# Transformer block with gated recurrence, three-group attention and gated feed-forward network

A Trainium2 kernel in Tile, and a series of changes to it. Each change is traced through the code, then its result is given.

The kernel normalises 1024 tokens of width 1024 and runs value, recurrence, attention and feed-forward stages, most of its large products as seven-product block multiplications. Each operand of these is split into a float32r high part and a low remainder, and `mm3` adds three Tensor-engine products per term in PSUM. Scalar and Vector make most of the splits and sums, GpSimd prepares weight sums and stores, and `load` issues fetches from the sync queue, each behind the previous one by `issue_after`. Tiles come from pools whose tags rotate over a fixed number of slots, and results pass between stages through DRAM tiles. The framework derives semaphores from the reads and writes it traces, while `issue_after` adds pure ordering edges on one engine.

## The inputs

The reference program's inputs, by name, type and shape:

~~~text
x: float32 [1, 1024, 1024]
positions: int32 [1, 1024]
pre_mix_norm: float32 [1, 1024]
w_in: float32 [1, 1024, 8704]
conv_w: float32 [1, 4, 1024]
conv_b: float32 [1, 1024]
w_rg: float32 [1, 16, 64, 64]
b_rg: float32 [1, 1024]
w_ig: float32 [1, 16, 64, 64]
b_ig: float32 [1, 1024]
lru_lambda: float32 [1, 1024]
w_lru_proj: float32 [1, 1024, 1024]
w_attn_proj: float32 [1, 512, 1024]
w_out: float32 [1, 1024, 1024]
post_mix_norm: float32 [1, 1024]
pre_ffn_norm: float32 [1, 1024]
w_ffn_gate: float32 [1, 1024, 2816]
w_ffn_up: float32 [1, 1024, 2816]
w_ffn_down: float32 [1, 2816, 1024]
post_ffn_norm: float32 [1, 1024]
~~~

## The kernel

This version passes the check below. Parts that the changes do not touch are left out, as marked.

~~~python
import math
from contextlib import ExitStack, contextmanager
import concourse.bass as bass
import concourse.tile as tile
from concourse import mybir
from concourse._compat import with_exitstack
F32 = mybir.dt.float32
F32R = mybir.dt.float32r
I32 = mybir.dt.int32
AF = mybir.ActivationFunctionType
OP = mybir.AluOpType
PSUM = bass.MemoryType.PSUM
DRAM = bass.MemoryType.DRAM
S = 1024
D = 1024
KT = D // 128
NT = S // 128
NH = 4
NG = 3
DFF = 2816
NF = DFF // 128
EPS = 1e-6
NEG = -1e30
LRU_C = 8.0
QSCALE = 128 ** -0.5
WARM = 16
PRE = 4
# ... lines 28 to 30 left out
HB = (0, 1, 10, 19)
STEPS = tuple((s.split()[0], int(s.split()[1])) for s in "s0 0,e0 2,s1 2,e1 3,st 3,s2 3,e2 5,w2 6,mg 5,w1 6,v0 7,m0 8,a0 8,a1 8,w0 10,a2 11,a3 12,a4 14,a5 14".split(","))
STEPS0 = tuple((s.split()[0], int(s.split()[1])) for s in "s0 -3,e0 -3,s1 -2,e1 -2,st 0,s2 -1,e2 -1,mg 1,w2 1,w1 1,m0 4,w0 5,v0 -1,a0 4,a1 4,a2 5,a3 8,a4 8,a5 8".split(","))
EP0 = 178
EARLYA = ((188, (-3,)),)
EARLYW = ((185, 0), (189, 1))
UT = 2
EARLYP = {6: (0,), 7: (1,)}
ORDER = [(s[0], int(s[1])) for s in "t6 h1 p2 p3 x5 h0 t7 x6 x4 h2 x7 h3".split()]
# ... lines 40 to 43 left out
V_CB, V_BR, V_BI, V_LAM, V_CW, V_GP, V_END = 0, 8, 16, 24, 32, 64, 72
C_ID, C_M, C_M2, C_INV, C_SGN, C_END = 0, 128, 384, 512, 513, 514
def two_pi_parts():
    import numpy as np
    c1 = np.floor(2 * np.pi * 2 ** 9) / 2 ** 9
    c2 = np.floor((2 * np.pi - c1) * 2 ** 22) / 2 ** 22
    c3 = 2 * np.pi - c1 - c2
    return float(c1), float(c2), float(c3)
@with_exitstack
def block(ctx, tc, a, out):
    nc = tc.nc
    V, A, G, T = nc.vector, nc.scalar, nc.gpsimd, nc.tensor
    const = ctx.enter_context(tc.tile_pool(name="const", bufs=1))
    sm = ctx.enter_context(tc.tile_pool(name="sm", bufs=2))
    wctx = ExitStack()
    wp = wctx.enter_context(tc.tile_pool(name="wp", bufs=3, reuse_waits="tile"))
    vctx = ExitStack()
    vp = vctx.enter_context(tc.tile_pool(name="vp", bufs=2, reuse_waits="tile"))
    xctx = ExitStack()
    xf = xctx.enter_context(tc.tile_pool(name="xf", bufs=1, reuse_waits="tile"))
    rctx = ExitStack()
    w0p = rctx.enter_context(tc.tile_pool(name="w0p", bufs=2, reuse_waits="tile"))
    sctx = ExitStack()
    sp = sctx.enter_context(tc.tile_pool(name="sp", bufs=1, reuse_waits="tile"))
    bp = None
    hctx = ExitStack()
    hp = hctx.enter_context(tc.tile_pool(name="hp", bufs=4, side="right", reuse_waits="tile"))
    pp = ctx.enter_context(tc.tile_pool(name="pp", bufs=8, space=PSUM))
    dp = ctx.enter_context(tc.tile_pool(name="dp", bufs=1, space=DRAM))
    def b4(name, dt=F32, shape=(128, 1024)):
        return bp.tile(list(shape), dt, name=name, tag="b4")
    def ps(name="ps"):
        return pp.tile([128, 512], F32, name=name, tag="ps")
    def f(t):
        return t.bitcast(F32)
    def split(src, hi, lo, he=None, le=None):
        if he is G:
            G.tensor_scalar(hi, src, 1.0, 0.0, op0=OP.mult, op1=OP.add)
        else:
            A.activation(hi, src, AF.Copy)
        (le or V).tensor_sub(lo, src, f(hi))
    last_ld = [None]
    def load(dst, src):
        if last_ld[0] is None:
            last_ld[0] = nc.sync.dma_start(dst, src)
        else:
            with tc.issue_after(last_ld[0].ins):
                last_ld[0] = nc.sync.dma_start(dst, src)
    def wraw(name="wraw", shape=(128, 1024)):
        return wp.tile(list(shape), F32, name=name, tag="wraw", bufs=2)
    def load_split(src, hi, lo, he=None, le=None, raw=None):
        raw = raw or wraw()
        load(raw, src)
        split(raw, hi, lo, he, le)
    def wunit(src, n=1024, he=None, le=None, raw=None):
        hi = wp.tile([128, n], F32R, name="whi", tag="whi")
        lo = wp.tile([128, n], F32R, name="wlo", tag="wlo")
        load_split(src, hi, lo, he, le, raw and raw("wr"))
        return hi, lo
    def h_tiles(name):
        ts = [hp.tile([128, 4, 1024], F32R, name=f"{name}{u}", tag="h16") for u in range(2)]
        return ts, [ts[k // 4][:, k % 4, :] for k in range(KT)]
    def mm3(o, terms, first=True, last=True):
        n = len(terms)
        for i, (lh, ll, rh, rl) in enumerate(terms):
            T.matmul(o, lh, rh, start=(first and i == 0), stop=False)
            T.matmul(o, lh, rl, start=False, stop=False)
            T.matmul(o, ll, rh, start=False, stop=(last and i == n - 1))
    def gain_bc(ap, name, eng=None, mk=None):
        t = (mk or b4)(name)
        (eng.dma_start if eng else load)(t, bass.AP(tensor=ap.tensor, offset=ap.offset, ap=[[0, 128], [1, D]]))
        return t
    warm = sm.tile([128, 1], F32, name="warm", bufs=1)
    V.memset(warm, 1.0)
    A.activation(warm, warm, AF.Sqrt)
    epsc = sp.tile([128, 1], F32, name="epsc")
    V.memset(epsc, EPS)
    gneg, gpos = (sp.tile([128, 8], F32, name=n) for n in ("gneg", "gpos"))
    wz = sp.tile([128, 640], F32R, name="wz")
    V.memset(f(wz), 0.0)
    ones = sp.tile([128, 128], F32, name="ones")
    V.memset(ones, 1.0)
    pw = ps("pw")
    def keep_warm(n):
        for i in range(n):
            T.matmul(pw, wz[:, 0:128], wz[:, 128:640], start=True, stop=True)
    keep_warm(WARM)
    A.dma_start(gpos, a["vecs"][:, V_GP:V_END])
    cst = const.tile([128, C_END], F32, name="cst")
    A.dma_start(cst, a["consts"])
    vec = const.tile([128, V_GP], F32, name="vec")
# ... lines 135 to 138 left out
    def vcol(base, i):
        return vec[:, base + i:base + i + 1]
# ... lines 141 to 143 left out
    def rstd_of(ss):
        v = sm.tile([128, 1], F32, name="rv", bufs=4)
        V.tensor_scalar(v, ss, 1.0 / D, EPS, op0=OP.mult, op1=OP.add)
        s = sm.tile([128, 1], F32, name="rs", bufs=4)
        last_act[0] = A.activation(s, v, AF.Sqrt)
        r = sm.tile([128, 1], F32, name="rr", bufs=4)
        V.reciprocal(r, s)
        q = sm.tile([128, 1], F32, name="rq", bufs=4)
        V.scalar_tensor_tensor(q, r, v, r, op0=OP.mult, op1=OP.mult)
        V.tensor_scalar(q, q, -0.5, 1.5, op0=OP.mult, op1=OP.add)
        o = sm.tile([128, 1], F32, name="ro", bufs=4)
        last_dve[0] = V.tensor_mul(o, r, q)
        return o
    def norm_rows(src, gain, xn=None):
        if xn is None:
            xn = b4("xn")
        ss = sm.tile([128, 1], F32, name="ss", bufs=4)
# ... lines 161 to 163 left out
    def nat(t, g):
        if g == 0:
            return t
        if g == 1:
            return t.rearrange("p (n i r) -> p n r i", n=2, r=4)
        return t.rearrange("p (m j) -> p j m", j=8)
    def srt(t, g):
        if g == 0:
            return t
        if g == 1:
            return t.rearrange("p (n r i) -> p n r i", n=2, r=4)
        return t.rearrange("p (j m) -> p j m", j=8)
    def half_in(p, g):
        if g == 0:
            return p
        if g == 1:
            return p.rearrange("p (i r) -> p r i", r=4)
        return p.rearrange("p (m j) -> p j m", j=8)
    def half_out(t, g, u):
        if g < 2:
            v = t[:, 512 * u:512 * u + 512]
            return v if g == 0 else v.rearrange("p (r i) -> p r i", r=4)
        return t.rearrange("p (j m) -> p j m", j=8)[:, :, 64 * u:64 * u + 64]
    def w_terms(w, k_, xh, xl, u, base=0):
        wh, wl = w
        c = slice(512 * u, 512 * u + 512)
        return [(wh[:, base + 128 * k:base + 128 * k + 128], wl[:, base + 128 * k:base + 128 * k + 128],
                 xh[k][:, c], xl[k][:, c]) for k in range(k_)]
    class Quad:
        pool = up = X = None
        P1B, W4 = 2, 1
        NAMES = dict(P1="b11", P2="b21", P6="t2", P7="t3", P5="t1", P3="b22", P4="t4")
        w = None
        def __init__(self, src, out, start=None, done=None):
            self.src, self.out, self.start, self.done = src, out, start, done
        def unit(self, src, names):
            hi = wp.tile([128, 1024], F32R, name="whi", tag="whi")
            lo = wp.tile([128, 1024], F32R, name="wlo", tag="wlo")
            split(src, hi, lo)
            for s, n in enumerate(names):
                c = slice(512 * s, 512 * s + 512)
                self.w[n] = hi[:, c], lo[:, c]
        def raw(self, s, name=None):
            if name:
                raw = Quad.pool.tile([128, 1024], F32, name=name)
            else:
                raw = wp.tile([128, 1024], F32, name="wraw", tag="wraw", bufs=2)
            load(raw, self.src[s])
            return raw
        def pre(self, name=None):
            self.w = {}
            self.unit(self.raw(0, name), ("P1", "P2"))
        def prep(self):
            r0, r1 = self.raw(0), self.raw(1)
            lo_, hi_ = slice(0, 512), slice(512, 1024)
            sa = Quad.pool.tile([128, 1024], F32, name="sa")
            sb = Quad.pool.tile([128, 1024], F32, name="sb")
            G.tensor_add(sb[:, lo_], r1[:, lo_], r1[:, hi_])
            G.tensor_sub(sa[:, lo_], sb[:, lo_], r0[:, lo_])
            G.tensor_sub(sa[:, hi_], r0[:, lo_], r1[:, lo_])
            G.tensor_sub(sb[:, hi_], r0[:, hi_], sa[:, lo_])
            if self.w is None:
                self.w = {}
                self.unit(r0, ("P1", "P2"))
            self.unit(sa, ("P6", "P7"))
            self.unit(sb, ("P5", "P3"))
            h4 = Quad.pool.tile([128, 512], F32R, name="w4h", bufs=Quad.W4)
            l4 = Quad.pool.tile([128, 512], F32R, name="w4l")
            split(r1[:, hi_], h4, l4)
            self.w["P4"] = h4, l4
        def mm(self, p):
# ... lines 235 to 240 left out
        def start_mm(self):
            self.b = self.mm("P1"), self.mm("P2")
        def keep(self):
            self.p1 = Quad.pool.tile([128, 512], F32, name="p1", bufs=Quad.P1B)
            A.activation(self.p1, self.b[0], AF.Copy)
        def head(self):
            self.start_mm()
            self.keep()
        def first(self):
            if self.start:
                self.start()
            self.out(0, 0, self.b[1], self.p1)
        def body(self):
            def plus(bank, x):
                y = Quad.up.tile([128, 512], F32, name="uw", bufs=3)
                V.tensor_add(y, bank, x)
                return y
            u2 = plus(self.mm("P6"), self.p1)
            yield
            w = plus(self.mm("P5"), u2)
            yield
            self.out(0, 1, self.mm("P3"), w)
            yield
            bank = self.mm("P7")
            self.out(1, 1, bank, w)
            v = plus(bank, u2)
            yield
            self.out(1, 0, self.mm("P4"), v)
            if self.done:
                self.done()
            yield
    def run_quads(quads, pre, tick=None):
        quads[0].prep()
        for j in range(pre):
            quads[j].first()
        for j, q in enumerate(quads):
            if j + 1 < len(quads):
                quads[j + 1].prep()
            for _ in q.body():
                if tick:
                    tick()
            if pre <= j + 1 < len(quads):
                quads[j + 1].head()
                if tick:
                    tick()
                quads[j + 1].first()
                if tick:
                    tick()
    rtd = dp.tile([NG, 2, 16, S], F32, name="rtd")
    lv = const.tile([128, 6, 8], F32, name="lv")
# ... lines 291 to 308 left out
    VT = {}
    vd = dp.tile([2, NG, S, 256], F32, name="vd")
    def v_block(pr, g, u):
        if g == 0:
            return vd[pr, g, 512 * u:512 * u + 512].rearrange("(p t) n -> p t n", t=4)
        if g == 1:
            return vd[pr, g, 512 * u:512 * u + 512].rearrange("(i r) n -> i r n", r=4)
        return vd[pr, g].rearrange("(i r) n -> i r n", r=8)[:, 4 * u:4 * u + 4]
    hth, hTh = h_tiles("hth")
    htl, hTl = h_tiles("htl")
    LO, HI = slice(0, 512), slice(512, 1024)
    def xq(name, shape=(128, 1024)):
        return xf.tile(list(shape), F32, name=name, tag="x", bufs=10)
    X = [xq("x", (128, 2, 512)) for _ in range(10)]
    xt = dict(zip(((1, 2), (1, 3), (2, 0), (2, 1), (0, 0), (0, 1), (1, 0), (1, 1), (0, 2), (0, 3)), X))
    x2 = [xt[2, j] for j in range(2)]
    def pair(ts, j, h):
        return ts[j // 2][:, 2 * (j % 2):2 * (j % 2) + 2, 512 * h:512 * h + 512]
    def x_load(h, j):
        load(xt[h, j], a["xT"][256 * j:256 * j + 256, 512 * h:512 * h + 512].rearrange("(k p) n -> p k n", p=128))
    W0, R0, XN = [], [], []
    def w0_load(j):
        R0.append(wraw() if j < 2 else w0p.tile([128, 1024], F32, name="w0r", tag="w0r"))
        load(R0[j], a["w_v0"][j])
    def w0_split(j):
        if j < 3:
            hi = wp.tile([128, 1024], F32R, name="whi", tag="whi")
            lo = wp.tile([128, 1024], F32R, name="wlo", tag="wlo")
        else:
            hi = sp.tile([128, 1024], F32R, name="w0h")
            lo = sp.tile([128, 1024], F32R, name="w0l")
        for k, c in enumerate((LO, HI)):
            gk = gpos[:, 2 * j + k:2 * j + k + 1]
            G.tensor_scalar(hi[:, c], R0[j][:, c], gk, 1.0, op0=OP.mult, op1=OP.mult)
            last_dve[0] = V.scalar_tensor_tensor(lo[:, c], R0[j][:, c], gk, f(hi[:, c]), op0=OP.mult, op1=OP.subtract)
        W0.append([t.rearrange("p (k n) -> p k n", n=512) for t in (hi, lo)])
    def put(h, j):
        hi = pair(hth, j, h)
        last_act[0] = A.activation(hi, xt[h, j], AF.Copy)
        last_dve[0] = V.tensor_sub(pair(htl, j, h), xt[h, j], f(hi))
    def row_load(t):
        XN.append(sp.tile([128, 1024], F32, name="xn", bufs=4))
        load(XN[t], a["x"][128 * t:128 * t + 128, :])
    def squares(t, ss):
        sq = sp.tile([128, 1024], F32, name="sq")
        last_act[0] = A.activation(sq, XN[t], AF.Square, accum_out=ss[:, t % 4:t % 4 + 1])
    def rates(ss):
        s = sp.tile([128, 4], F32, name="rs4", bufs=2)
        last_act[0] = A.activation(s, ss, AF.Sqrt, bias=epsc, scale=1.0 / D)
        r = sp.tile([128, 4], F32, name="rr4", bufs=2)
        V.reciprocal(r, s)
        e = sp.tile([128, 4], F32, name="re4", bufs=2)
# ... lines 361 to 364 left out
        dg = sp.tile([128, 4, 128], F32, name="dg")
        for t in range(4):
            last_dve[0] = V.tensor_scalar(dg[:, t], ident, e[:, t:t + 1], None, op0=OP.mult)
        rb = ps("prb")
        last_rb[0] = T.matmul(rb, ones, dg.rearrange("p t n -> p (t n)"), start=True, stop=True)
        return r, rb
    def normed(h, j, rb):
        for k in range(2):
            x = xt[h, j][:, k]
            V.scalar_tensor_tensor(x, x, gneg[:, 2 * j + k:2 * j + k + 1], rb, op0=OP.mult, op1=OP.mult)
    def v0_mm(bk, h, j):
        def mm(k, t, i):
            c = slice(512 * h + 128 * t, 512 * h + 128 * t + 128)
            x, w = ((hTh, 0), (hTh, 1), (hTl, 0))[i]
            T.matmul(bk[t], x[k][:, c], W0[j][w][:, k % 2], start=(k == 0 and i == 0), stop=(k == KT - 1 and i == 2))
        if j == 0 and h == 0:
            for i in range(3):
                for k in range(2):
                    for t in range(4):
                        mm(k, t, i)
        else:
            for k in range(2 * j, 2 * j + 2):
                for t in range(4):
                    for i in range(3):
                        mm(k, t, i)
    def v0_out(bk, h, r):
        vs = sp.tile([128, 4, 512], F32, name="vs0")
        for t in range(4):
            A.activation(vs[:, t, :], bk[t], AF.Copy, scale=r[:, t:t + 1])
        for pr in range(2):
            G.dma_start(v_block(pr, 0, h), vs[:, :, 256 * pr:256 * pr + 256])
    def x_diffs(j):
        b11, b12, b21, b22 = (xt[h, 2 * u + j] for u in range(2) for h in range(2))
        V.tensor_sub(b11, b12, b11)
        V.tensor_sub(x2[j], b22, b11)
        V.tensor_sub(b21, b21, x2[j])
        V.tensor_sub(b12, b22, b12)
    for j in range(4):
        x_load(0, j)
        w0_load(j)
# ... lines 405 to 414 left out
    ss = [sp.tile([128, 4], F32, name=f"ss{h}") for h in range(2)]
    for j in range(4):
        if j == 0:
            w0_split(j)
            with tc.issue_after(last_dve[0].ins):
                put(0, j)
        else:
            with tc.issue_after(last_dve[0].ins):
                put(0, j)
                w0_split(j)
        if j < 3:
            v0_mm(bk0, 0, j)
    for t in range(4):
        squares(t, ss[0])
    r0, rb = rates(ss[0])
    with tc.issue_after(last_rb[0].ins):
        v0_mm(bk0, 0, 3)
    for j in range(2):
        put(1, j)
    for t in range(4, NT):
        squares(t, ss[1])
    with tc.issue_after(last_act[0].ins):
        for j in range(2, 4):
            put(1, j)
    for j in range(4):
        normed(0, j, rb)
    bk1 = [ps("pv") for _ in range(4)]
    v0_mm(bk1, 1, 0)
    r1, rb = rates(ss[1])
    with tc.issue_after(last_act[0].ins):
        v0_out(bk0, 0, r0)
    with tc.issue_after(last_rb[0].ins):
        v0_mm(bk1, 1, 1)
    v0_mm(bk1, 1, 2)
    v0_mm(bk1, 1, 3)
    with tc.issue_after(last_dve[0].ins):
        for j in range(4):
            normed(1, j, rb)
        for j in range(4):
            put(0, j)
    v0_out(bk1, 1, r1)
    sctx.close()
    tctx = ExitStack()
    tp = tctx.enter_context(tc.tile_pool(name="tp1", bufs=1, side="right", reuse_waits="tile"))
    X1 = {n: [tp.tile([128, 4, 512], F32R, name=f"{n}{s}1") for s in "hl"] for n in ("t1", "t3", "t4")}
    X1["b11"] = hth[0][:, :, LO], htl[0][:, :, LO]
    X1["t2"] = hth[0][:, :, HI], htl[0][:, :, HI]
    X1["b21"] = hth[1][:, :, LO], htl[1][:, :, LO]
    X1["b22"] = hth[1][:, :, HI], htl[1][:, :, HI]
    def x_split(n, src):
        for j in range(2):
            c = slice(2 * j, 2 * j + 2)
            A.activation(X1[n][0][:, c], src[j], AF.Copy)
            V.tensor_sub(X1[n][1][:, c], src[j], f(X1[n][0][:, c]))
    def x_sums(t, fl, x2c, X, names):
        c0 = slice(128 * t - 512, 128 * t - 384)
        c1 = slice(128 * t, 128 * t + 128)
        b11, b12 = fl[0][:, :, c0], fl[0][:, :, c1]
        b21, b22 = fl[1][:, :, c0], fl[1][:, :, c1]
        def put(n, src):
            if n in names:
                hi, lo = X[n][0][:, :, c0], X[n][1][:, :, c0]
                A.activation(hi, src, AF.Copy)
                V.tensor_sub(lo, src, f(hi))
        def diff(o, p, q):
            G.tensor_sub(o, p, q)
            return o
        put("t1", diff(b11, b12, b11))
        put("t2", diff(x2c, b22, b11))
        put("t4", diff(b21, b21, x2c))
        put("t3", diff(b12, b22, b12))
        put("b22", b22)
    def rope_tables():
        whole = [xq("rot") for _ in range(3)]
        pos_i, ang, nn, nh, tmp = (whole[i // 2][:, 384 * (i % 2):384 * (i % 2) + 384] for i in range(5))
        pos_i = pos_i.bitcast(I32)
        pos = a["positions"]
        A.dma_start(pos_i.rearrange("p (g n) -> p g n", g=NG),
                    bass.AP(tensor=pos.tensor, offset=pos.offset, ap=[[384, 8], [0, 16], [1, 384]]))
        V.tensor_copy(ang, pos_i)
        c1, c2, c3 = two_pi_parts()
        MAGIC = 1.5 * 2 ** 23
        V.tensor_scalar(ang, ang, cst[:, C_INV:C_INV + 1], None, op0=OP.mult)
        V.tensor_scalar(nn, ang, 1.0 / (2 * math.pi), MAGIC, op0=OP.mult, op1=OP.add)
        V.tensor_scalar(nn, nn, -MAGIC, None, op0=OP.add)
        V.tensor_scalar(nh, nn, 2.0 ** -11, MAGIC, op0=OP.mult, op1=OP.add)
        V.tensor_scalar(nh, nh, -MAGIC, 2.0 ** 11, op0=OP.add, op1=OP.mult)
        V.tensor_sub(tmp, nn, nh)
        for cc, parts in ((c1, (nh, tmp)), (c2, (nh, tmp)), (c3, (nn,))):
            for part in parts:
                V.scalar_tensor_tensor(ang, part, -cc, ang, op0=OP.mult, op1=OP.add)
        V.tensor_scalar(ang, ang, -math.pi, math.pi, op0=OP.max, op1=OP.min)
        V.scalar_tensor_tensor(tmp, ang, -1.0, ang, op0=OP.mult, op1=OP.min)
        V.tensor_scalar(tmp, tmp, math.pi / 2, None, op0=OP.add)
        A.activation(nn, ang, AF.Sin)
        A.activation(nh, tmp, AF.Sin)
        for s, src in ((0, nh), (1, nn)):
            for g in range(NG):
                G.dma_start(rtd[g, s].rearrange("f (b n) -> b f n", b=8), src[:, 128 * g:128 * g + 128])
    def v_mm(w, n):
        wh, wl = (t.rearrange("p (k n) -> p k n", n=256) for t in w)
        xh, xl = X1[n]
        bk = [ps("pv") for _ in range(2)]
        for q in range(4):
            mm3(bk[q // 2][:, 256 * (q % 2):256 * (q % 2) + 256],
                [(xh[:, k, 128 * q:128 * q + 128], xl[:, k, 128 * q:128 * q + 128], wh[:, k, :], wl[:, k, :])
                     for k in range(4)])
        return bk
    def v_split(src):
        hi = wp.tile([128, 1024], F32R, name="whi", tag="whi")
        lo = wp.tile([128, 1024], F32R, name="wlo", tag="wlo")
        A.activation(hi, src, AF.Copy)
        last_dve[0] = V.tensor_sub(lo, src, f(hi))
        return hi, lo
    def v_start(g):
        return [v_mm(wunit(a["w_v"][0, g - 1, u]), n) for u, n in enumerate(("b11", "b21"))]
    def v_raw(g):
        r = [None] * 5
        for n in (2, 3, 0, 4, 1):
            if g == 1:
                r[n] = xq("vr")
            elif n in (2, 3):
                r[n] = w0p.tile([128, 1024], F32, name="vr", tag="w0r")
            elif n == 1:
                r[n] = xq("vr")
            else:
                r[n] = wraw()
            if n < 4:
                load(r[n], a["w_v"][n // 2, g - 1, n % 2])
        return r
    def v_sums(r):
        a11, a12, a21, a22, s3 = r
        V.tensor_sub(s3, a11, a21)
        V.tensor_add(a21, a21, a22)
        V.tensor_sub(a11, a21, a11)
        last_dve[0] = V.tensor_sub(a12, a12, a11)
    def v_quad(g, b, nxt, r, late=()):
        def add2(name, bk, x, y=None):
            if y is None:
                y = xq(name)
            for n, c in enumerate((LO, HI)):
                V.tensor_add(y[:, c], bk[n], x[:, c])
            return y
        def out(pr, u, bk, x):
            t = vp.tile([128, 4, 256], F32, name="vs")
            add2(None, bk, x, t.rearrange("p q n -> p (q n)"))
            G.dma_start(vd[pr, g, 512 * u:512 * u + 512].rearrange("(q p) n -> p q n", p=128), t)
        a11, a12, a21, a22, s3 = r
        p1 = xq("vp1")
        for n, c in enumerate((LO, HI)):
            A.activation(p1[:, c], b[0][n], AF.Copy)
        out(0, 0, b[1], p1)
        late = list(late)
        def split_and(src):
            w = v_split(src)
            if late:
                late.pop(0)()
            return w
        u2 = add2("vu", v_mm(split_and(a11), "t2"), p1)
        w = add2("vw", v_mm(split_and(a21), "t1"), u2)
        out(0, 1, v_mm(split_and(a12), "b22"), w)
        bk = v_mm(v_split(s3), "t3")
        out(1, 1, bk, w)
        v = add2("vw", bk, u2)
        b2 = v_mm(v_split(a22), "t4")
        if nxt:
            nb = v_start(nxt)
        out(1, 0, b2, v)
        return nb if nxt else None
    b = v_start(2)
    r = v_raw(2)
    v_sums(r)
    x_diffs(0)
    x_diffs(1)
    x_split("t2", x2)
    put(1, 2)
    put(1, 3)
    def x_late(n, x):
        def go():
            with tc.issue_after(last_dve[0].ins):
                x_split(n, x)
        return go
    b = v_quad(2, b, 1, r, (x_late("t1", [xt[0, 0], xt[0, 1]]), x_late("t3", [xt[1, 0], xt[1, 1]]),
                            x_late("t4", [xt[0, 2], xt[0, 3]])))
    r = v_raw(1)
    v_sums(r)
    v_quad(1, b, None, r)
    rope_tables()
    kinds = {n: dp.tile([8, 128, S], F32, name=n + "d") for n in ("xr", "gr", "gl", "ga")}
    qkd = dp.tile([NG, NH, 2, 128, S], F32, name="qkd")
    ld = dp.tile([8, 128, S], F32, name="ld")
    def proj(w0, w1, fn, dst, g=0):
        def start():
            q.fb = [op1.tile([128, 1024], F32, name="fb", bufs=3) for _ in range(2)]
        def out(n, u, bank, add):
            t = q.fb[n]
            o = half_out(t, g, u)
            V.tensor_add(o, half_in(bank, g), half_in(add, g))
            if fn is not None:
                A.activation(o, o, fn)
        def done():
            for n in range(2):
                G.dma_start(dst[n], q.fb[n])
        q = Quad((w0, w1), out, start, done)
        return q
    def wpair(name, fn, i):
        k = {"xr": "w_xr", "gr": "w_gr", "gl": "w_g", "ga": "w_g"}[name]
        b = 2 * i + (8 if name == "ga" else 0)
        return proj(a[k][b], a[k][b + 1], fn, kinds[name][2 * i:2 * i + 2])
    q1 = []
    for i in range(4):
        q1 += [wpair("gr", AF.Gelu_apprx_tanh, i), wpair("xr", None, i)]
    for g in range(NG):
        for h in range(NH):
            q1.append(proj(a["w_q"][4 * g + h], a["w_k"][4 * g + h], None, qkd[g, h], g))
    for n in ("gl", "ga"):
        q1 += [wpair(n, AF.Sigmoid, i) for i in range(4)]
    Quad.X = X1
    def b2(name, dt=F32, shape=(128, 512)):
        return lp.tile(list(shape), dt, name=name, tag="b2")
    LW = {}
    def lru_a(cb, u):
        w = LW[cb, u] = {}
        xr = b2("xr_", F32, (128, 515))
        if u == 0:
            V.memset(xr[:, 0:3], 0.0)
            load(xr[:, 3:515], kinds["xr"][cb, :, 0:512])
        else:
            load(xr, kinds["xr"][cb, :, 509:1024])
        if u == 0:
# ... lines 645 to 656 left out
    def lru_b(cb, u):
# ... lines 658 to 678 left out
        if u == 0:
            c = LW[cb, "c"] = sm.tile([128, 1], F32, name="carry", bufs=4)
# ... lines 681 to 683 left out
    RT = {}
# ... lines 685 to 703 left out
    def late_rates():
        with tc.issue_after(last_dve[0].ins):
            decay_rates()
# ... lines 707 to 715 left out
    clock = [0]
    def tick():
        clock[0] += 1
        for fn, args in todo.pop(clock[0], ()):
            fn(*args)
# ... lines 721 to 728 left out
    ap = actx.enter_context(tc.tile_pool(name="ap", bufs=2, reuse_waits="tile"))
    lp = lctx.enter_context(tc.tile_pool(name="lp", bufs=B2, reuse_waits="tile"))
    op1 = fctx.enter_context(tc.tile_pool(name="op1", bufs=1, side="right", reuse_waits="tile"))
    Quad.pool = Quad.up = fctx.enter_context(tc.tile_pool(name="qp", bufs=1, side="right", reuse_waits="tile"))
    QK = {}
    ep = None
    def fetch_qk(h, g):
        if (h, g) not in QK and h < NH:
            QK[h, g] = [ebuf("qk") for _ in range(2)]
            for s in range(2):
                load(QK[h, g][s], qkd[g, h, s])
    def ebuf(name):
        return ep.tile([128, 1024], F32, name=name, tag="e")
    PB = {}
    ST = {}
    def has_prev(g, tt):
        return (g == 0 and tt > 0) or (g == 1 and tt >= 4)
    def scores(h, g, i):
        fetch_qk(h, g)
        q, k = QK[h, g]
        if h not in ST:
            ST[h] = {"J": ap.tile([128, 2, 3, 8], F32, name="J")}
        if i == 0:
            ST[h]["mx", g] = ap.tile([128, 8], F32, name="mx", bufs=3)
            ST[h]["pb", g] = {}
        mx = ST[h]["mx", g]
        W = 128 if g == 2 else 256
# ... lines 756 to 782 left out
    def expo(h, g):
        J = ST[h]["J"]
        if g == 2:
            nm, dn = J[:, 0, 2, :], J[:, 1, 2, :]
        else:
            st = ap.tile([128, 2, 8], F32, name=f"st{g}")
# ... lines 789 to 801 left out
    def stats0(h):
        J = ST[h]["J"]
        p = ps("ptr")
        T.transpose(p[0:16, 0:128], ST[h][0].rearrange("p s t -> p (s t)"), ident)
        rw = ap.tile([16, 128], F32, name="rw", bufs=1)
# ... lines 807 to 809 left out
    def merge(h):
        J = ST[h]["J"]
        nM = ap.tile([128, 8], F32, name="nM")
        V.tensor_tensor(nM, J[:, 0, 0, :], J[:, 0, 1, :], op=OP.min)
        V.tensor_tensor(nM, nM, J[:, 0, 2, :], op=OP.min)
        e = ap.tile([128, 3, 8], F32, name="je")
        V.tensor_sub(e, nM[:, None, :].to_broadcast([128, 3, 8]), J[:, 0])
        A.activation(e, e, AF.Exp)
        w = ap.tile([128, 3, 8], F32, name="jw")
        V.tensor_mul(w, e, J[:, 1])
        z = ap.tile([128, 8], F32, name="jz")
# ... lines 821 to 824 left out
        rw = ap.tile([8, 128], F32, name="rwc", bufs=1)
        G.dma_start(rw, e[:, 0, :])
        c1 = ap.tile([128, 8], F32, name="cw1")
# ... lines 828 to 831 left out
    def merge0(h):
        p = ps("ptr")
        T.transpose(p[:, 0:8], ST[h]["c"][0], ident[0:8, 0:8])
        c0 = ap.tile([128, 8], F32, name="cw0")
        A.activation(c0, p[:, 0:8], AF.Copy)
        ST[h]["c"][0] = c0
    OT = {}
    def weigh(h, g):
        for tt in range(8):
            pbt = PB[h, g, tt]
            if g < 2 and not has_prev(g, tt):
                pbt = pbt[:, 128:]
            G.tensor_scalar(pbt, pbt, ST[h]["c"][g][:, tt:tt + 1], 1.0, op0=OP.mult, op1=OP.mult)
    def values(pr, g, u):
        if (pr, g, u) not in VT:
            VT[pr, g, u] = rbuf("vt", "r0" if g == 2 or (g == 1 and u) else "r2").rearrange("p (t n) -> p t n", n=256)
            load(VT[pr, g, u], v_block(pr, g, u))
        return VT[pr, g, u]
    def attend(h):
# ... lines 851 to 853 left out
        for g in (2, 1, 0):
            for u in range(2):
                blocks = []
                for tt in range(4 * u, 4 * u + 4):
                    if has_prev(g, tt):
                        blocks.append((tt, PB[h, g, tt][:, 0:128], tt - (1 if g == 0 else 4)))
                    blocks.append((tt, PB[h, g, tt][:, 128:256] if g < 2 else PB[h, g, tt], tt))
                for i in range(0, len(blocks), 4):
                    jobs.append((g, u, blocks, i))
        po = None
        late = None
        for job in jobs + [None]:
            if job is not None:
# ... lines 867 to 871 left out
                pts = ptp.tile([128, 512], F32, name="pts")
                A.activation(pts[:, :128 * len(chunk)], pt[:, :128 * len(chunk)], AF.Copy)
                new = (g, u, blocks, i, pts)
            if late is not None:
                g, u, blocks, i, pl = late
                if i == 0:
                    po = ps("po")
                for j, (tt, blk, kb) in enumerate(blocks[i:i + 4]):
                    first = not any(b[0] == tt for b in blocks[:i + j])
                    last = not any(b[0] == tt for b in blocks[i + j + 1:])
                    vt = values(pr, g, kb // 4)[:, kb % 4, 128 * hs:128 * hs + 128]
                    T.matmul(po[:, 128 * (tt % 4):128 * (tt % 4) + 128], vt,
                             pl[:, 128 * j:128 * j + 128], start=first, stop=last)
                if i + 4 >= len(blocks):
                    if g == 2:
                        A.activation(nat(o, 2)[:, 4 * u:4 * u + 4, :], po.rearrange("p (j m) -> p j m", j=4), AF.Copy)
                    elif g == 1:
                        ov = nat(o, 1)[:, u]
                        V.tensor_add(ov, po.rearrange("p (r i) -> p r i", r=4), ov)
                    else:
                        ov = o[:, 512 * u:512 * u + 512]
                        V.tensor_add(ov, po, ov)
            late = new if job is not None else None
            yield
    plan = {}
    def at(c, fn, *args):
        plan.setdefault(c, []).append((fn, args))
    def run(gen, n):
        for _ in range(n):
            next(gen, None)
    def after(c):
        for fn, args in plan.pop(c, ()):
            fn(*args)
    for h in range(NH):
        g = attend(h)
        steps = dict(
            s0=[(scores, h, 0, i) for i in range(4)] + [(fetch_qk, h, 1)], e0=[(expo, h, 0)],
            s1=[(scores, h, 1, i) for i in range(4)] + [(fetch_qk, h, 2)], e1=[(expo, h, 1)],
            st=[(stats0, h)], s2=[(scores, h, 2, i) for i in range(2)] + [(fetch_qk, h + 1, 0)],
            e2=[(expo, h, 2)], mg=[(merge, h)], w2=[(weigh, h, 2)], w1=[(weigh, h, 1)],
            m0=[(merge0, h)], w0=[(weigh, h, 0)], v0=[(values, h // 2, u, v) for u in (2, 1, 0) for v in range(2)])
        for n in range(6):
            steps[f"a{n}"] = [(run, g, 2 if n < 5 else 4)]
        for n, t in STEPS if h else STEPS0:
            for fn, *args in steps[n]:
                at(t + HB[h], fn, *args)
    for j in range(PRE1):
        q1[j].keep()
    def open_ep():
        nonlocal ep
        lctx.close()
        ep = ectx.enter_context(tc.tile_pool(name="ep", bufs=6, reuse_waits="tile"))
    todo.setdefault(EP0, []).append((open_ep, ()))
    YL = {}
    def yl_weights(nb):
        YL[nb] = wunit(a["w_lp"][nb])
    for c, nb in EARLYW:
        todo.setdefault(c, []).append((yl_weights, (nb,)))
    for n, (fn, args) in enumerate(EARLYA):
        todo.setdefault(fn, []).append((after, args))
    run_quads(q1, PRE1, tick)
    assert not todo
    fctx.close()
    tctx.close()
    hctx.close()
    bctx = ExitStack()
    bp = bctx.enter_context(tc.tile_pool(name="bp", bufs=B4, reuse_waits="tile"))
    ptp = bctx.enter_context(tc.tile_pool(name="ptp", bufs=3, reuse_waits="tile"))
    hctx = ExitStack()
    rp = hctx.enter_context(tc.tile_pool(name="rp", bufs=1, side="right", reuse_waits="tile"))
    def rbuf(name, tag, dt=F32):
        return rp.tile([128, 1024], dt, name=name, tag=tag, bufs=4)
    lraw = [rbuf("lraw", "r0") for _ in range(4)]
    lTh = [rbuf("lTh", "r1", F32R) for _ in range(4)]
    lraw += [rbuf("lraw", "r2") for _ in range(4)]
    lTl = [rbuf("lTl", "r3", F32R) for _ in range(4)]
    lTh += [b4("lTh", F32R) for _ in range(4)]
    lTl += [b4("lTl", F32R) for _ in range(4)]
    m1d = dp.tile([KT, 128, S], F32, name="m1d")
    mixd = dp.tile([KT, 128, S], F32, name="mixd")
    x1d = dp.tile([S, D], F32, name="x1d")
    def yl_fetch(nb):
        if nb < KT:
            if nb not in YL:
                YL[nb] = wunit(a["w_lp"][nb])
            YL[nb] = YL[nb], b4("mix")
            load(YL[nb][1], kinds["gl"][nb])
# ... lines 959 to 1008 left out
    xp_ = right.enter_context(tc.tile_pool(name="xp_", bufs=1, side="right", reuse_waits="tile"))
    XB = {n: [xp_.tile([128, 4, 512], F32R, name=f"{n}{s}") for s in "hl"] for n in ("b11", "b21")}
    h2ctx = ExitStack()
    h2p = h2ctx.enter_context(tc.tile_pool(name="h2p", bufs=1, side="right", reuse_waits="tile"))
    h2f = [h2p.tile([128, 4, 1024], F32, name=f"h2f{u}") for u in range(2)]
    wo = []
    G0 = 2
    def post_norm(bk, gain, resid, dst=None):
        y = b4("y")
        s2 = sm.tile([128, 2], F32, name="ss2", bufs=4)
        for n in range(2):
            A.activation(y[:, 512 * n:512 * n + 512], bk[n], AF.Square, accum_out=s2[:, n:n + 1])
        ss = sm.tile([128, 1], F32, name="ss", bufs=4)
# ... lines 1022 to 1032 left out
    XN = {}
    def e_post(t, bk):
# ... lines 1035 to 1039 left out
        if t >= NT - 2:
            xn = wp.tile([128, 1024], F32, name="xnw", tag=("whi", "wlo")[t % 2])
# ... lines 1042 to 1056 left out
    def mix_split(src, shape):
        hi = wp.tile(shape, F32R, name="mhi", tag="whi")
        lo = wp.tile(shape, F32R, name="mlo", tag="wlo")
        load_split(src, hi, lo, raw=wraw("mraw", shape))
        return hi, lo
    FO = {}
    def hidden(i):
        def start():
            FO[i] = op.tile([128, 4, 512], F32, name="fo", bufs=2)
        def gate(n, u, bank, add):
            g = FO[i][:, 2 * n + u, :]
            V.tensor_add(g, bank, add)
            A.activation(g, g, AF.Silu)
        def up(n, u, bank, add):
            g = FO[i][:, 2 * n + u, :]
            ut = op.tile([128, 512], F32, name="ut", bufs=UT)
            V.tensor_add(ut, bank, add)
            G.tensor_mul(g, g, ut)
        def sums():
            g = FO[i]
            s = op.tile([128, 3, 512], F32, name="fs", bufs=1)
# ... lines 1078 to 1086 left out
    quads = [q for i in range(NF // 2) for q in hidden(i)]
    def pre(j):
        quads[j].pre((None, None, None, None)[j])
    banks = {t: [ps("pe"), ps("pe")] for t in range(G0)}
# ... lines 1091 to 1103 left out
    def mix_tile(t):
        return mix_split(mixd[:, :, 128 * t:128 * t + 128].rearrange("k p n -> p k n"), [128, KT, 128])
# ... lines 1106 to 1126 left out
    tp = left.enter_context(tc.tile_pool(name="tp", bufs=1, reuse_waits="tile"))
    fp = left.enter_context(tc.tile_pool(name="fp", bufs=1, reuse_waits="tile"))
    for n in ("t2", "t3", "t1", "b22", "t4"):
        XB[n] = [tp.tile([128, 4, 512], F32R, name=f"{n}{s}") for s in "hl"]
    Quad.pool, Quad.X, Quad.P1B, Quad.W4 = fp, XB, PRE, 2
    fd = dp.tile([NF // 2, 128, 7, 512], F32, name="fd")
    def x_cols(t):
        x2 = fp.tile([128, 512], F32, name="x2", bufs=2).rearrange("p (k n) -> p k n", k=4)
        x_sums(t, h2f, x2, XB, XB)
# ... lines 1136 to 1139 left out
    op = octx.enter_context(tc.tile_pool(name="op", bufs=1, side="right", reuse_waits="tile"))
    Quad.up = op
    run_quads(quads, PRE)
    LAST = 2
    LOOK = 2
    EARLY = 1
    NP = NF // 2
    GROUPS = [(0,)] + [(i, i + 1) for i in range(1, NP, 2)]
    def down(bk, t, i, w):
        ts = slice(128 * t, 128 * t + 128)
        ah, al, bh, bl = w
# ... lines 1151 to 1154 left out
    def four():
        return [ps("pd") for _ in range(4)]
    banks = four()
    for i in range(EARLY):
        raw = wp.tile([128, 1024], F32, name="wraw", tag="wraw", bufs=2)
        load(raw[:, LO], fd[i, :, 0])
        load(raw[:, HI], a["w_dn"][256 * i:256 * i + 128, LO])
        hi = wp.tile([128, 1024], F32R, name="whi", tag="whi")
        lo = wp.tile([128, 1024], F32R, name="wlo", tag="wlo")
# ... lines 1164 to 1170 left out
    yp = ctx.enter_context(tc.tile_pool(name="yp", bufs=1, reuse_waits="tile"))
    gl = ctx.enter_context(tc.tile_pool(name="gl", bufs=1, reuse_waits="tile"))
    ys = [[yp.tile([128, 1024], F32, name=f"y{u}{t}") for t in range(4)] for u in range(2)]
    gpf = yp.tile([128, 1024], F32, name="gpf")
    ya, yb = ys
    W = {}
    def w_down(g, odd, c):
        n = len(GROUPS[g])
        if (g, odd) not in W:
            W[g, odd] = gl.tile([128, n, 1024], F32, name="wd", tag=("we", "wo")[odd], bufs=len(GROUPS))
        r = 256 * GROUPS[g][0]
        load(W[g, odd][:, :, c], a["w_dn"][r:r + 256 * n, c].rearrange("(g o p) c -> o p g c", o=2, p=128)[odd])
    def fop(src, name, n):
        hi = gl.tile([128, n, 512], F32R, name=name + "h", tag=name + "h", bufs=LOOK + 1)
        lo = gl.tile([128, n, 512], F32R, name=name + "l", tag=name + "l", bufs=LOOK + 1)
        split(src, hi, lo)
        return hi, lo
    def operands(p, g):
        i, n = GROUPS[g][0], len(GROUPS[g])
        ar = gl.tile([128, n, 512], F32, name="ar", tag="ar", bufs=2)
# ... lines 1191 to 1209 left out
    def square(y, n):
        c = slice(512 * n, 512 * n + 512)
        q = gl.tile([128, 512], F32, name="sq", tag="sq", bufs=2)
        A.activation(q, y[:, c], AF.Square, accum_out=SS[id(y)][:, n:n + 1])
    def gained(u, t, n):
        c, co = (slice(512 * k, 512 * k + 512) for k in (n, n ^ u))
        G.tensor_mul(ys[u][t][:, c], ys[u][t][:, c], gpf[:, co])
    def scale(u, t):
        s2 = SS[id(ys[u][t])]
        ss = sm.tile([128, 1], F32, name="ss", bufs=4)
        V.tensor_add(ss, s2[:, 0:1], s2[:, 1:2])
        RS[u, t] = rstd_of(ss)
# ... lines 1222 to 1232 left out
    def load_x1(q):
        x = gl.tile([128, 2, 1024], F32, name="x1r", tag="we", bufs=len(GROUPS))
        load(x, x1d[256 * q:256 * q + 256, :].rearrange("(g p) c -> p g c", p=128))
        x1r.extend(x[:, k] for k in range(2))
    SS, RS = {}, {}
    for y in ya + yb:
        SS[id(y)] = yp.tile([128, 2], F32, name="ssg", bufs=8)
# ... lines 1240 to 1264 left out
    BLOCK = {"P1": 0, "P2": 2, "P3": 6, "P6": 5, "P7": 1, "P5": 4, "P4": 3}
    steps = [(p, g) for p in BLOCK for g in range(EARLY if p == "P1" else 0, len(GROUPS))]
    ops = {}
    def fetch(n):
        if n < len(steps):
            ops[steps[n]] = operands(*steps[n])
# ... lines 1271 to 1300 left out
def _lay_out(i):
# ... lines 1302 to 1304 left out
    def nblocks(w):
        k, n = w.shape
        return np.ascontiguousarray(
            w.reshape(k // 128, 128, n // 128, 128).transpose(2, 1, 0, 3).reshape(n // 128, 128, k))
    def cols(v):
        return v.reshape(8, 128).T
    def token_orders(p):
        g1 = p.reshape(2, 128, 4).transpose(0, 2, 1)
        g2 = p.reshape(128, 8).T
        return np.ascontiguousarray(np.stack([v.reshape(8, 128) for v in (p, g1, g2)], axis=1))
# ... lines 1315 to 1352 left out
    c[:, C_INV] = np.tile(inv, 8)
    c[:, C_SGN] = np.tile(np.repeat(np.array([-1.0, 1.0], f32), 16), 4)
    o["consts"] = c
    return o
def INV_FREQ(np):
    return np.array([1, 0.440366596, 0.193922743, 0.0853971019, 0.0376060307, 0.0165604409, 0.00729266461, 0.00321144611, 0.00141421356, 0.000622772437, 0.000274248188, 0.000120769735, 5.31829573e-05, 2.34199997e-05, 1.03133852e-05, 4.54167048e-06], np.float32)
def kernel(**inputs):
# ... lines 1360 to 1366 left out
    for name, v in _lay_out(inputs).items():
        arrays[f"in_{name}"] = v
        args[name] = nc.dram_tensor(f"in_{name}", v.shape, _mybir.dt.from_np(v.dtype), kind="ExternalInput").ap()
    out = nc.dram_tensor("out", (S, D), _mybir.dt.float32, kind="ExternalOutput").ap()
# ... lines 1371 to 1375 left out
~~~

## The check

Each version is built for the chip and then run in the instruction-level simulator with its race detector on. The run must end, and the outputs must be finite and agree with the reference within bounds. A version can fail by a data race (a PSUM bank conflict among them), a semaphore race, a deadlock, NaN or inf, wrong values, a read of memory that it has not written, or a refusal by the build. The simulator fills memory that was never written with NaN and refuses most reads of bytes that still belong to an earlier tile. Tile gives a tile its slot at its first write; tiles of one tag take their slots in the order in which the code first writes them, while other ready work may be reordered; a deadlock over slots is found when the kernel is built.

## Change 1, to the kernel above

~~~diff
--- before.py
+++ after.py
@@ -213,15 +213,16 @@
         def pre(self, name=None):
             self.w = {}
             self.unit(self.raw(0, name), ("P1", "P2"))
-        def prep(self):
+        def prep(self, first=None):
             r0, r1 = self.raw(0), self.raw(1)
             lo_, hi_ = slice(0, 512), slice(512, 1024)
             sa = Quad.pool.tile([128, 1024], F32, name="sa")
             sb = Quad.pool.tile([128, 1024], F32, name="sb")
-            G.tensor_add(sb[:, lo_], r1[:, lo_], r1[:, hi_])
-            G.tensor_sub(sa[:, lo_], sb[:, lo_], r0[:, lo_])
-            G.tensor_sub(sa[:, hi_], r0[:, lo_], r1[:, lo_])
-            G.tensor_sub(sb[:, hi_], r0[:, hi_], sa[:, lo_])
+            E = first or G
+            E.tensor_add(sb[:, lo_], r1[:, lo_], r1[:, hi_])
+            E.tensor_sub(sa[:, lo_], sb[:, lo_], r0[:, lo_])
+            E.tensor_sub(sa[:, hi_], r0[:, lo_], r1[:, lo_])
+            E.tensor_sub(sb[:, hi_], r0[:, hi_], sa[:, lo_])
             if self.w is None:
                 self.w = {}
                 self.unit(r0, ("P1", "P2"))
@@ -269,8 +270,8 @@
             if self.done:
                 self.done()
             yield
-    def run_quads(quads, pre, tick=None):
-        quads[0].prep()
+    def run_quads(quads, pre, tick=None, first=None):
+        quads[0].prep(first)
         for j in range(pre):
             quads[j].first()
         for j, q in enumerate(quads):
@@ -320,7 +321,7 @@
     def xq(name, shape=(128, 1024)):
         return xf.tile(list(shape), F32, name=name, tag="x", bufs=10)
     X = [xq("x", (128, 2, 512)) for _ in range(10)]
-    xt = dict(zip(((1, 2), (1, 3), (2, 0), (2, 1), (0, 0), (0, 1), (1, 0), (1, 1), (0, 2), (0, 3)), X))
+    xt = dict(zip(((0, 0), (0, 1), (1, 2), (1, 3), (2, 0), (2, 1), (1, 0), (1, 1), (0, 2), (0, 3)), X))
     x2 = [xt[2, j] for j in range(2)]
     def pair(ts, j, h):
         return ts[j // 2][:, 2 * (j % 2):2 * (j % 2) + 2, 512 * h:512 * h + 512]
@@ -393,12 +394,11 @@
             A.activation(vs[:, t, :], bk[t], AF.Copy, scale=r[:, t:t + 1])
         for pr in range(2):
             G.dma_start(v_block(pr, 0, h), vs[:, :, 256 * pr:256 * pr + 256])
-    def x_diffs(j):
-        b11, b12, b21, b22 = (xt[h, 2 * u + j] for u in range(2) for h in range(2))
-        V.tensor_sub(b11, b12, b11)
-        V.tensor_sub(x2[j], b22, b11)
-        V.tensor_sub(b21, b21, x2[j])
-        V.tensor_sub(b12, b22, b12)
+    def x_diff(n):
+        for j in range(2):
+            b11, b12, b21, b22 = (xt[h, 2 * u + j] for u in range(2) for h in range(2))
+            o, p, q = dict(t1=(b11, b12, b11), t2=(x2[j], b22, b11), t4=(b21, b21, x2[j]), t3=(b12, b22, b12))[n]
+            last_dve[0] = V.tensor_sub(o, p, q)
     for j in range(4):
         x_load(0, j)
         w0_load(j)
@@ -465,7 +465,7 @@
         for j in range(2):
             c = slice(2 * j, 2 * j + 2)
             A.activation(X1[n][0][:, c], src[j], AF.Copy)
-            V.tensor_sub(X1[n][1][:, c], src[j], f(X1[n][0][:, c]))
+            last_dve[0] = V.tensor_sub(X1[n][1][:, c], src[j], f(X1[n][0][:, c]))
     def x_sums(t, fl, x2c, X, names):
         c0 = slice(128 * t - 512, 128 * t - 384)
         c1 = slice(128 * t, 128 * t + 128)
@@ -510,7 +510,7 @@
         A.activation(nh, tmp, AF.Sin)
         for s, src in ((0, nh), (1, nn)):
             for g in range(NG):
-                G.dma_start(rtd[g, s].rearrange("f (b n) -> b f n", b=8), src[:, 128 * g:128 * g + 128])
+                (A if s else nc.sync).dma_start(rtd[g, s].rearrange("f (b n) -> b f n", b=8), src[:, 128 * g:128 * g + 128])
     def v_mm(w, n):
         wh, wl = (t.rearrange("p (k n) -> p k n", n=256) for t in w)
         xh, xl = X1[n]
@@ -530,7 +530,7 @@
         return [v_mm(wunit(a["w_v"][0, g - 1, u]), n) for u, n in enumerate(("b11", "b21"))]
     def v_raw(g):
         r = [None] * 5
-        for n in (2, 3, 0, 4, 1):
+        for n in (2, 0, 3, 4, 1):
             if g == 1:
                 r[n] = xq("vr")
             elif n in (2, 3):
@@ -546,9 +546,10 @@
         a11, a12, a21, a22, s3 = r
         V.tensor_sub(s3, a11, a21)
         V.tensor_add(a21, a21, a22)
-        V.tensor_sub(a11, a21, a11)
-        last_dve[0] = V.tensor_sub(a12, a12, a11)
-    def v_quad(g, b, nxt, r, late=()):
+        last_dve[0] = V.tensor_sub(a11, a21, a11)
+    def v_sum4(r):
+        V.tensor_sub(r[1], r[1], r[0])
+    def v_quad(g, b, nxt, r, late=(), w1=None):
         def add2(name, bk, x, y=None):
             if y is None:
                 y = xq(name)
@@ -570,7 +571,7 @@
             if late:
                 late.pop(0)()
             return w
-        u2 = add2("vu", v_mm(split_and(a11), "t2"), p1)
+        u2 = add2("vu", v_mm(w1 or split_and(a11), "t2"), p1)
         w = add2("vw", v_mm(split_and(a21), "t1"), u2)
         out(0, 1, v_mm(split_and(a12), "b22"), w)
         bk = v_mm(v_split(s3), "t3")
@@ -583,23 +584,33 @@
         return nb if nxt else None
     b = v_start(2)
     r = v_raw(2)
-    v_sums(r)
-    x_diffs(0)
-    x_diffs(1)
-    x_split("t2", x2)
-    put(1, 2)
-    put(1, 3)
-    def x_late(n, x):
-        def go():
-            with tc.issue_after(last_dve[0].ins):
-                x_split(n, x)
-        return go
-    b = v_quad(2, b, 1, r, (x_late("t1", [xt[0, 0], xt[0, 1]]), x_late("t3", [xt[1, 0], xt[1, 1]]),
-                            x_late("t4", [xt[0, 2], xt[0, 3]])))
+    x_diff("t1")
+    x_diff("t2")
+    with tc.issue_after(last_dve[0].ins):
+        v_sums(r)
+    with tc.issue_after(last_dve[0].ins):
+        x_split("t2", x2)
+    with tc.issue_after(last_dve[0].ins):
+        w1 = v_split(r[0])
+    with tc.issue_after(last_dve[0].ins):
+        x_split("t1", [xt[0, 0], xt[0, 1]])
+        v_sum4(r)
+        put(1, 2)
+        put(1, 3)
+    def late_t3():
+        with tc.issue_after(last_dve[0].ins):
+            v_sum4(r2)
+            x_split("t3", [xt[1, 0], xt[1, 1]])
+    def late_t4():
+        x_diff("t4")
+        x_split("t4", [xt[0, 2], xt[0, 3]])
+    r2 = r
+    b = v_quad(2, b, 1, r, (late_t3, late_t4), w1)
     r = v_raw(1)
     v_sums(r)
+    v_sum4(r)
+    rope_tables()
     v_quad(1, b, None, r)
-    rope_tables()
     kinds = {n: dp.tile([8, 128, S], F32, name=n + "d") for n in ("xr", "gr", "gl", "ga")}
     qkd = dp.tile([NG, NH, 2, 128, S], F32, name="qkd")
     ld = dp.tile([8, 128, S], F32, name="ld")
@@ -929,7 +940,7 @@
         todo.setdefault(c, []).append((yl_weights, (nb,)))
     for n, (fn, args) in enumerate(EARLYA):
         todo.setdefault(fn, []).append((after, args))
-    run_quads(q1, PRE1, tick)
+    run_quads(q1, PRE1, tick, V)
     assert not todo
     fctx.close()
     tctx.close()
~~~

The change splits x_diffs and v_sums into separately placed steps, reorders xt, moves rope_tables earlier, changes rtd's DMA queues and runs the first prep on Vector. Two things are to be checked: whether the "x" slots can be granted in first-write order with x2 first written in x_diff, and whether xt[1, 0] and xt[1, 1] hold b22 minus b12 when x_split("t3") reads them.

`xq` gives tag "x" ten slots. The eight `xt` tiles that `put` reads hold eight, the load of `r[1]` in `v_raw(2)` takes the ninth and `x2[0]` the tenth, so `x2[1]` in `x_diff("t2")` needs one back. `late_t4` carries no `issue_after`. At `j` = 0 its `x_diff("t4")` needs only `xt[0, 2]` and `x2[0]`, and the first half of `x_split("t4", ...)` is the last reader of `xt[0, 2]`. That work can go ahead, so the slot is granted.

`xt[1, 0]` and `xt[1, 1]` are `b12`, and only `t3=(b12, b22, b12)` puts the difference there. The calls pass "t1", "t2" and "t4"; none passes "t3". `x_split("t3", ...)` therefore copies plain `b12`, and `v_mm(v_split(s3), "t3")` spoils `out(1, 1)` and `out(1, 0)` in both groups.

A second fault: `v_sum4(r)` and `v_sum4(r2)`, with `r2 = r`, subtract `a11` from `a12` twice. It is consumed earlier but reaches only `out(0, 1)` of group 2. Values are compared only at the output, which carries both errors.

Verdict: it gives wrong values.

Result: the version gave wrong values.

~~~text
output 0 (1, 1024, 1024): relative error 1.290e+00 (under 2e-2 is asked for); farthest at (0, 841, 91): 17.933475494384766 for -23.413612365722656
~~~

## Change 2, to the kernel above

~~~diff
--- before.py
+++ after.py
@@ -510,7 +510,7 @@
         A.activation(nh, tmp, AF.Sin)
         for s, src in ((0, nh), (1, nn)):
             for g in range(NG):
-                G.dma_start(rtd[g, s].rearrange("f (b n) -> b f n", b=8), src[:, 128 * g:128 * g + 128])
+                (A if s else nc.sync).dma_start(rtd[g, s].rearrange("f (b n) -> b f n", b=8), src[:, 128 * g:128 * g + 128])
     def v_mm(w, n):
         wh, wl = (t.rearrange("p (k n) -> p k n", n=256) for t in w)
         xh, xl = X1[n]
@@ -530,7 +530,7 @@
         return [v_mm(wunit(a["w_v"][0, g - 1, u]), n) for u, n in enumerate(("b11", "b21"))]
     def v_raw(g):
         r = [None] * 5
-        for n in (2, 3, 0, 4, 1):
+        for n in (2, 0, 3, 4, 1):
             if g == 1:
                 r[n] = xq("vr")
             elif n in (2, 3):
~~~

The change issues the rtd writes from the sync and Scalar queues instead of GpSimd, and makes v_raw fetch r[0] before r[3]. Two things are to be checked: whether the new first-write order over the "wraw", "w0r" and "x" slots can be satisfied along load's issue_after chain, and whether the rtd writes on the new queues stay ordered after the Sin activations and before any reuse of nn and nh.

For group 2 the chain now loads `r[2]`, `r[0]`, `r[3]`, `r[1]`; `r[4]` is written by `V.tensor_sub(s3, a11, a21)`. The two "w0r" slots held `R0[2]` and `R0[3]`, read in `w0_split`. The two "wraw" slots hold the raw tiles of `v_start(2)`, read by their own splits. In "x", eight `xt` tiles, `r[1]` and `x2[0]` make ten, and `x2[1]` follows `xt[1, 2]`, which `x_diffs(0)` and the edge-free `put(1, 2)` finish reading. Group 1's five tiles are first writes 16 to 20; the ten `xt` and `x2` tiles give ten slots back. None of these readers needs a load further along the chain, so no circle forms.

Both Sin activations write `nh` and `nn`, and six DMAs read them. Those reads are traced, so each DMA waits for its activation on either queue. The Trainium skill, "DMA: Bandwidth & Descriptors", lets SP and ACT issue plain copies; both sides here are F32. A tile's release depends on every accessor, so the bytes pass on only after the DMAs complete.

Verdict: it passes the check.

Result: the version passed the check.

## Change 3, on top of change 2

~~~diff
--- before.py
+++ after.py
@@ -465,7 +465,7 @@
         for j in range(2):
             c = slice(2 * j, 2 * j + 2)
             A.activation(X1[n][0][:, c], src[j], AF.Copy)
-            V.tensor_sub(X1[n][1][:, c], src[j], f(X1[n][0][:, c]))
+            last_dve[0] = V.tensor_sub(X1[n][1][:, c], src[j], f(X1[n][0][:, c]))
     def x_sums(t, fl, x2c, X, names):
         c0 = slice(128 * t - 512, 128 * t - 384)
         c1 = slice(128 * t, 128 * t + 128)
@@ -530,7 +530,7 @@
         return [v_mm(wunit(a["w_v"][0, g - 1, u]), n) for u, n in enumerate(("b11", "b21"))]
     def v_raw(g):
         r = [None] * 5
-        for n in (2, 0, 3, 4, 1):
+        for n in (2, 3, 0, 4, 1):
             if g == 1:
                 r[n] = xq("vr")
             elif n in (2, 3):
~~~

The change records x_split's Vector subtraction in last_dve and puts v_raw's order back to 2, 3, 0, 4, 1. Two things are to be checked: whether every later issue_after(last_dve[0].ins) still names an earlier instruction, so that its edges form no cycle, and whether the "wraw", "w0r" and "x" slots are free when v_raw's loads need them in the restored order.

`x_split("t2", x2)` assigns `last_dve`, but `put(1, 2)` and `put(1, 3)` follow and assign it again. The other three calls come from `x_late` through `split_and`, which runs `v_split`, itself an assignment, before `late.pop(0)()`. `go` evaluates `last_dve[0].ins` on entry, before `x_split` assigns anything. So "t1" stands behind the subtraction of `v_split(a11)`, "t3" behind that of `a21` and "t4" behind that of `a12`; `v_split(s3)` then replaces the last record. Every edge points back in trace order, and no cycle can form.

In group 2 the chain loads `r[2]`, `r[3]`, `r[0]`, `r[1]`. The first two take the "w0r" slots of `R0[2]` and `R0[3]` after `w0_split`. `r[0]` and `s3` take the two "wraw" slots of `v_start(2)`, whose splits wait for their own loads, earlier in the chain, and for "whi" and "wlo" slots that `v0_mm` frees. `r[1]` is the ninth first write of tag "x", which has ten slots. In group 1 the five "x" tiles are first writes 16 to 20, and the ten `xt` and `x2` tiles are released by `x_diffs`, `put` and `x_split`, which wait for none of these loads.

Verdict: it passes the check.

Result: the version passed the check.

## Change 4, on top of change 2

~~~diff
--- before.py
+++ after.py
@@ -213,15 +213,16 @@
         def pre(self, name=None):
             self.w = {}
             self.unit(self.raw(0, name), ("P1", "P2"))
-        def prep(self):
+        def prep(self, first=None):
             r0, r1 = self.raw(0), self.raw(1)
             lo_, hi_ = slice(0, 512), slice(512, 1024)
             sa = Quad.pool.tile([128, 1024], F32, name="sa")
             sb = Quad.pool.tile([128, 1024], F32, name="sb")
-            G.tensor_add(sb[:, lo_], r1[:, lo_], r1[:, hi_])
-            G.tensor_sub(sa[:, lo_], sb[:, lo_], r0[:, lo_])
-            G.tensor_sub(sa[:, hi_], r0[:, lo_], r1[:, lo_])
-            G.tensor_sub(sb[:, hi_], r0[:, hi_], sa[:, lo_])
+            E = first or G
+            E.tensor_add(sb[:, lo_], r1[:, lo_], r1[:, hi_])
+            E.tensor_sub(sa[:, lo_], sb[:, lo_], r0[:, lo_])
+            E.tensor_sub(sa[:, hi_], r0[:, lo_], r1[:, lo_])
+            E.tensor_sub(sb[:, hi_], r0[:, hi_], sa[:, lo_])
             if self.w is None:
                 self.w = {}
                 self.unit(r0, ("P1", "P2"))
@@ -269,8 +270,8 @@
             if self.done:
                 self.done()
             yield
-    def run_quads(quads, pre, tick=None):
-        quads[0].prep()
+    def run_quads(quads, pre, tick=None, first=None):
+        quads[0].prep(first)
         for j in range(pre):
             quads[j].first()
         for j, q in enumerate(quads):
@@ -320,8 +321,10 @@
     def xq(name, shape=(128, 1024)):
         return xf.tile(list(shape), F32, name=name, tag="x", bufs=10)
     X = [xq("x", (128, 2, 512)) for _ in range(10)]
-    xt = dict(zip(((1, 2), (1, 3), (2, 0), (2, 1), (0, 0), (0, 1), (1, 0), (1, 1), (0, 2), (0, 3)), X))
+    xt = dict(zip(((0, 0), (0, 1), (1, 2), (1, 3), (2, 0), (2, 1), (1, 0), (1, 1), (0, 2), (0, 3)), X))
     x2 = [xt[2, j] for j in range(2)]
+    for x in x2:
+        V.memset(x[:, 0, 0:1], 0.0)
     def pair(ts, j, h):
         return ts[j // 2][:, 2 * (j % 2):2 * (j % 2) + 2, 512 * h:512 * h + 512]
     def x_load(h, j):
@@ -393,12 +396,11 @@
             A.activation(vs[:, t, :], bk[t], AF.Copy, scale=r[:, t:t + 1])
         for pr in range(2):
             G.dma_start(v_block(pr, 0, h), vs[:, :, 256 * pr:256 * pr + 256])
-    def x_diffs(j):
-        b11, b12, b21, b22 = (xt[h, 2 * u + j] for u in range(2) for h in range(2))
-        V.tensor_sub(b11, b12, b11)
-        V.tensor_sub(x2[j], b22, b11)
-        V.tensor_sub(b21, b21, x2[j])
-        V.tensor_sub(b12, b22, b12)
+    def x_diff(n):
+        for j in range(2):
+            b11, b12, b21, b22 = (xt[h, 2 * u + j] for u in range(2) for h in range(2))
+            o, p, q = dict(t1=(b11, b12, b11), t2=(x2[j], b22, b11), t4=(b21, b21, x2[j]), t3=(b12, b22, b12))[n]
+            last_dve[0] = V.tensor_sub(o, p, q)
     for j in range(4):
         x_load(0, j)
         w0_load(j)
@@ -465,7 +467,7 @@
         for j in range(2):
             c = slice(2 * j, 2 * j + 2)
             A.activation(X1[n][0][:, c], src[j], AF.Copy)
-            V.tensor_sub(X1[n][1][:, c], src[j], f(X1[n][0][:, c]))
+            last_dve[0] = V.tensor_sub(X1[n][1][:, c], src[j], f(X1[n][0][:, c]))
     def x_sums(t, fl, x2c, X, names):
         c0 = slice(128 * t - 512, 128 * t - 384)
         c1 = slice(128 * t, 128 * t + 128)
@@ -546,9 +548,10 @@
         a11, a12, a21, a22, s3 = r
         V.tensor_sub(s3, a11, a21)
         V.tensor_add(a21, a21, a22)
-        V.tensor_sub(a11, a21, a11)
-        last_dve[0] = V.tensor_sub(a12, a12, a11)
-    def v_quad(g, b, nxt, r, late=()):
+        last_dve[0] = V.tensor_sub(a11, a21, a11)
+    def v_sum4(r):
+        V.tensor_sub(r[1], r[1], r[0])
+    def v_quad(g, b, nxt, r, late=(), w1=None):
         def add2(name, bk, x, y=None):
             if y is None:
                 y = xq(name)
@@ -570,10 +573,10 @@
             if late:
                 late.pop(0)()
             return w
-        u2 = add2("vu", v_mm(split_and(a11), "t2"), p1)
+        u2 = add2("vu", v_mm(w1 or split_and(a11), "t2"), p1)
         w = add2("vw", v_mm(split_and(a21), "t1"), u2)
         out(0, 1, v_mm(split_and(a12), "b22"), w)
-        bk = v_mm(v_split(s3), "t3")
+        bk = v_mm(split_and(s3), "t3")
         out(1, 1, bk, w)
         v = add2("vw", bk, u2)
         b2 = v_mm(v_split(a22), "t4")
@@ -583,23 +586,37 @@
         return nb if nxt else None
     b = v_start(2)
     r = v_raw(2)
-    v_sums(r)
-    x_diffs(0)
-    x_diffs(1)
-    x_split("t2", x2)
-    put(1, 2)
-    put(1, 3)
-    def x_late(n, x):
-        def go():
-            with tc.issue_after(last_dve[0].ins):
-                x_split(n, x)
-        return go
-    b = v_quad(2, b, 1, r, (x_late("t1", [xt[0, 0], xt[0, 1]]), x_late("t3", [xt[1, 0], xt[1, 1]]),
-                            x_late("t4", [xt[0, 2], xt[0, 3]])))
+    x_diff("t1")
+    x_diff("t2")
+    with tc.issue_after(last_dve[0].ins):
+        v_sums(r)
+    with tc.issue_after(last_dve[0].ins):
+        x_split("t2", x2)
+    with tc.issue_after(last_dve[0].ins):
+        w1 = v_split(r[0])
+    with tc.issue_after(last_dve[0].ins):
+        x_split("t1", [xt[0, 0], xt[0, 1]])
+        put(1, 2)
+        x_diff("t3")
+        put(1, 3)
+    early = last_dve[0].ins
+    def late_a12():
+        with tc.issue_after(last_dve[0].ins):
+            v_sum4(r2)
+    def late_t3():
+        with tc.issue_after(last_dve[0].ins):
+            x_split("t3", [xt[1, 0], xt[1, 1]])
+    def late_t4():
+        with tc.issue_after(early):
+            x_diff("t4")
+            x_split("t4", [xt[0, 2], xt[0, 3]])
+    r2 = r
+    b = v_quad(2, b, 1, r, (late_a12, late_t3, late_t4), w1)
     r = v_raw(1)
     v_sums(r)
+    v_sum4(r)
+    rope_tables()
     v_quad(1, b, None, r)
-    rope_tables()
     kinds = {n: dp.tile([8, 128, S], F32, name=n + "d") for n in ("xr", "gr", "gl", "ga")}
     qkd = dp.tile([NG, NH, 2, 128, S], F32, name="qkd")
     ld = dp.tile([8, 128, S], F32, name="ld")
@@ -929,7 +946,7 @@
         todo.setdefault(c, []).append((yl_weights, (nb,)))
     for n, (fn, args) in enumerate(EARLYA):
         todo.setdefault(fn, []).append((after, args))
-    run_quads(q1, PRE1, tick)
+    run_quads(q1, PRE1, tick, V)
     assert not todo
     fctx.close()
     tctx.close()
~~~

The change splits x_diffs and v_sums into separately placed steps, memsets one column of each x2 tile at the start, moves rope_tables earlier and runs the first prep on Vector. Two things are to be checked: whether the ten "x" slots come free in the order in which xq tiles are first written, and whether late_a12, late_t3 and late_t4 each precede the reads of what they write.

The memsets write both `x2` tiles first and the eight `xt` tiles follow, filling the ten "x" slots; `r[1]` of `v_raw(2)` is eleventh. `v_sums` no longer reads it and uses `r[0]`, `r[2]` and `r[3]`, loaded ahead. `x_split("t1", ...)` ends the use of `xt[0, 0]` and `xt[0, 1]`, which can serve `r[1]` and `vp1`. `x_diff("t3")` with the two `put` calls frees two more for `vu` and the first `vw`; `x_split("t3", ...)` frees one for the second. `v_raw(1)` and the three "rot" tiles bring the demand to thirteen releases, and fifteen earlier tiles can give them. The four tiles of `v_quad(1, ...)` raise it to seventeen, and the three "rot" tiles, whose readers wait for nothing in that call, make eighteen. `x_diff("t2")` overwrites all of `x2`, so no memset zero survives.

`w1` is a tuple, so `split_and(a11)` is skipped. `split_and(a21)` pops `late_a12`, whose `v_sum4(r2)` precedes the split of `a12`. `split_and(a12)` pops `late_t3` before the "t3" product, and `split_and(s3)` pops `late_t4` before the "t4" product. `early` is the subtraction of `put(1, 3)`, traced long before, and each write is traced ahead of its reader, so it reaches it in order.

Verdict: it passes the check.

Result: the version passed the check.
